# A change to a kernel

A Trainium2 kernel in raw Bass. Each change is traced through the code before it is run; then its result is given, and at the end why.

## The inputs

From the reference program:

~~~python
D_MODEL = 1024
BATCH = 1
SEQ = 1024
DEPTH = 1
GRID_W = 64
CTX_LEN = 256
HEAD_DIM = 64
N_Q_HEADS = 12
N_KV_HEADS = 4
Q_PER_KV = N_Q_HEADS // N_KV_HEADS
ATTN_WIDTH = N_Q_HEADS * HEAD_DIM
KV_WIDTH = N_KV_HEADS * HEAD_DIM
N_FOURIER_GROUPS = 4
FOURIER_GROUP_DIM = 64
FOURIER_WIDTH = N_FOURIER_GROUPS * FOURIER_GROUP_DIM
MIX_WIDTH = FOURIER_WIDTH + ATTN_WIDTH
IN_WIDTH = FOURIER_WIDTH + ATTN_WIDTH + 2 * KV_WIDTH
Q_BLOCK = 128
ROPE_BASE = 10000.0
N_EXPERTS = 16
EC_CAPACITY_FACTOR = 2
D_EXPERT = 2048
N_MOD = 6
NORM_EPS = 1e-6
kernel_name = "hymba_fnet_gqa_ec_moe_dit"
_drawn_inputs = setup_inputs
def setup_inputs(seed: int = 0) -> dict:
    key = jax.random.key(seed)
    ks = jax.random.split(key, 20)
    f32 = jnp.float32
    nrm = lambda k, shp, s: jax.random.normal(k, shp, f32) * s
    return {
        "x": nrm(ks[0], (BATCH, SEQ, D_MODEL), 1.0),
        "c": nrm(ks[1], (BATCH, D_MODEL), 1.0),
        "ctx": nrm(ks[2], (BATCH, CTX_LEN, D_MODEL), 1.0),
        "c_ctx": nrm(ks[3], (D_MODEL,), 1.0),
        "w_mod": nrm(ks[4], (DEPTH, D_MODEL, N_MOD * D_MODEL), 0.5 * D_MODEL ** -0.5),
        "b_mod": nrm(ks[5], (DEPTH, N_MOD * D_MODEL), 0.02),
        "norm_mix_g": 1.0 + nrm(ks[6], (DEPTH, D_MODEL), 0.1),
        "norm_ffn_g": 1.0 + nrm(ks[7], (DEPTH, D_MODEL), 0.1),
        "w_in": nrm(ks[8], (DEPTH, D_MODEL, IN_WIDTH), D_MODEL ** -0.5),
        "w_four": nrm(ks[9], (DEPTH, N_FOURIER_GROUPS, FOURIER_GROUP_DIM, FOURIER_GROUP_DIM), FOURIER_GROUP_DIM ** -0.5),
        "q_norm_g": 1.0 + nrm(ks[10], (DEPTH, HEAD_DIM), 0.1),
        "k_norm_g": 1.0 + nrm(ks[11], (DEPTH, HEAD_DIM), 0.1),
        "w_out": nrm(ks[12], (DEPTH, MIX_WIDTH, D_MODEL), MIX_WIDTH ** -0.5),
        "w_router": nrm(ks[13], (DEPTH, D_MODEL, N_EXPERTS), D_MODEL ** -0.5),
        "w_gate": nrm(ks[14], (DEPTH, N_EXPERTS, D_MODEL, D_EXPERT), D_MODEL ** -0.5),
        "w_up": nrm(ks[15], (DEPTH, N_EXPERTS, D_MODEL, D_EXPERT), D_MODEL ** -0.5),
        "w_down": nrm(ks[16], (DEPTH, N_EXPERTS, D_EXPERT, D_MODEL), D_EXPERT ** -0.5),
        "final_norm_g": 1.0 + nrm(ks[17], (D_MODEL,), 0.1),
    }
def setup_inputs(seed=0):
    import zlib
    import numpy as np
    out = dict(_drawn_inputs(seed))
    spreads = {}
    factors = {'ctx': 8.0,
     'c_ctx': 3.504,
     'b_mod': 4.156,
     'norm_mix_g': 4.409,
     'norm_ffn_g': 3.05,
     'q_norm_g': 8.0,
     'k_norm_g': 8.0}
    for name, (base, spread) in spreads.items():
        noise = np.random.default_rng([zlib.crc32(name.encode()), seed]).standard_normal(out[name].shape)
        drawn = base * np.exp(spread * noise) if base else spread * noise
        out[name] = __import__('jax').numpy.asarray(drawn.astype(out[name].dtype))
    for name, factor in factors.items():
        out[name] = (out[name] * factor).astype(out[name].dtype)
    return out
~~~

## The kernel

This version passes the check below. Parts that the changes do not touch are left out, as marked.

~~~python
from contextlib import ExitStack
import numpy as np
import concourse.bass as bass
from concourse import mybir
P = 128
D = 1024
N = 1024
L = 256
HD = 64
NQ, NKV = 12, 4
REP = NQ // NKV
FG, FD = 4, 64
# ... lines 13 to 15 left out
QK = QW + KW
NH = NQ + NKV
E = 16
# ... lines 19 to 23 left out
KD = D // P
TL, TC = N // P, L // P
TS = TL + TC
# ... lines 27 to 29 left out
UM = 256
# ... lines 31 to 36 left out
AX = mybir.AxisListType.X
INPUTS = ["x", "c", "ctx", "c_ctx", "b_mod", "norm_mix_g", "norm_ffn_g", "w_four",
          "q_norm_g", "k_norm_g", "w_out", "w_router", "final_norm_g"]
def constants():
    n, m = np.arange(N // 2)[:, None], np.arange(N // 2)[None, :]
    m = np.concatenate([m[:, 0::2], m[:, 1::2]], 1)
    turn = 2 * np.pi * ((n * m) % N) / N
# ... lines 44 to 52 left out
    half = HD // 4
# ... lines 54 to 67 left out
def build(nc, a, out):
# ... lines 69 to 71 left out
    def sem(name):
        return ctx.enter_context(nc.semaphore(name))
    def sb(name, shape, dt=F32, where=ctx):
        return where.enter_context(nc.sbuf_tensor(name, shape, dt))
# ... lines 76 to 78 left out
    w_mod, w_in = a["w_mod"], a["w_in"]
    def row(v):
        return v.partition_broadcast(P)
    q_d = dram("q_scratch", [TL, NQ, HD, 2 * P], F32)
    mod_d = dram("mod_scratch", [4 * D], F32)
    h2_d = dram("h2_scratch", [N, D], F32)
    acc_d = dram("acc_scratch", [N, D], F32)
    with ctx:
        psum = ctx.enter_context(nc.psum_tensor("banks", [P, 8, 512], F32))
        ident = sb("ident", [P, P])
        ones = sb("ones", [P, P])
        G1, SH2, SC2, G2 = range(4)
# ... lines 91 to 95 left out
        unit_in = nc_phase_a(nc, sem, a, psum, ident, ones, eps_c, ks, vs, f_tok, q_d, mod_d, x_d, ctx_d, w_mod, w_in)
        y_t = sb("y_t", [P, 2, N], F32, K)
        rows = ctx.enter_context(nc.sbuf_tensor("rows", [P, 4, D], F32, side="right"))
        aff = ctx.enter_context(nc.sbuf_tensor("aff", [E, N], F32, side="right"))
        nc_phase_b(nc, ctx, sem, sb, a, K, psum, ident, ones, rows, aff, eps_c, ks, vs, f_tok, y_t,
                   q_d, mod_d, h2_d, acc_d, x_d)
        K.close()
        nc_phase_m(nc, ctx, sem, sb, a, psum, ident, rows, aff, eps_c, h2_d, acc_d, out_d, unit_in)
def after(eng, sem_, v):
    if not (isinstance(v, int) and v <= 0):
        eng.wait_ge(sem_, v)
def nc_phase_a(nc, sem, a, psum, ident, ones, eps_c, ks, vs, f_tok, q_d, mod_d, x_d, ctx_d, w_mod, w_in):
    KB = 1024
    base = (nc.sbuf_base + 63) // 64 * 64
    def at(name, shape, dt, off):
        return nc.alloc_sbuf_tensor_at(name, shape, dt, offset=base + off)
    NCH = IN // UC
    CW = KD * UC
    HALF_UNIT = KD * UM // 2
    RING = 3
# ... lines 116 to 118 left out
    h_hi = [at(f"a_h_hi{i}", [P, KD, P], F32R, (96 + 4 * i) * KB) for i in range(2)]
    h_lo = [at(f"a_h_lo{i}", [P, KD, P], F32R, (104 + 4 * i) * KB) for i in range(2)]
    h_f = [at(f"a_h_f{i}", [P, KD, P], F32, (104 + 4 * i) * KB) for i in range(2)]
    prj = at("a_prj", [P, QK], F32, 112 * KB)
    qkn = at("a_qkn", [P, QK], F32, 116 * KB)
    ring = [at(f"a_ring{i}", [P, HALF_UNIT], F32, (120 + 4 * i) * KB) for i in range(RING)]
    xt = at("a_xt", [P, D], F32, 132 * KB)
    sq = at("a_sq", [P, QK], F32, 136 * KB)
# ... lines 127 to 134 stand in the diff
    c_sig = at("a_c_sig", [P, KD, 2], F32, small + 1024)
    bg_col = at("a_bg_col", [P, 3 * KD], F32, small + 1088)
    mod_col = at("a_mod_col", [P, 2, 2, KD], F32, small + 1184)
    stat = at("a_stat", [P, 2, 4], F32, small + 1312)
    ss = at("a_ss", [P, 4, NH], F32, small + 1344)
    bm_col, g_col = bg_col[:, 0:2 * KD], bg_col[:, 2 * KD:3 * KD]
    slot_at = (16, 24, 0, 8, 96, 104, 112, 120)
    slot = [at(f"a_slot{i}", [P, KD, UM], F32, o * KB) for i, o in enumerate(slot_at)]
    s = {n: sem("a_" + n) for n in (
# ... lines 144 to 156 stand in the diff
    def qt_count(n):
# ... lines 158 to 165 stand in the diff
            for r, v in ((0, a["c"].rearrange("b (k p) -> (b k) p", p=P)), (KD, a["c_ctx"].rearrange("(k p) -> k p", p=P)),
                         (2 * KD, a["b_mod"][0][0:2 * D].rearrange("(k p) -> k p", p=P)),
                         (4 * KD, a["norm_mix_g"][0].rearrange("(k p) -> k p", p=P))):
                sp.dma_start(vec[r:r + v.shape[0], :], v).then_inc(s["small_in"], 16)
            for u in range(NC_UNITS):
                sp.dma_start(slot[u][:, :, :].rearrange("p k n -> p (k n)"), w_mod[u]).then_inc(unit_in[u], 16)
            for c in (2, 1, 0):
                sp.dma_start(w_raw[:, c, :, :].rearrange("p k n -> p (k n)"), w_in[c]).then_inc(w_raw_in[c], 16)
                if c == 2:
# ... lines 175 to 188 stand in the diff
                    rows_ = slice(par * HD, (par + 1) * HD)
                    if lat(n):
                        sp.dma_start(q_d[n - TC].rearrange("(j b) d n -> b d j n", b=2)[par],
                                     qst[rows_, 0:6, :, :].rearrange("p j a n -> p j (a n)").bitcast(F32)).then_inc(s["q_out"], 16)
# ... lines 193 to 205 stand in the diff
        def _(pool):
            pool.memset(ident[:, :], 0.0).then_inc(s["pool_order"], 1)
            pool.memset(ones[:, :], 1.0)
            pool.memset(eps_c[:, 0:1], -0.5)
            pool.memset(eps_c[:, 1:2], EPS * D)
            pool.wait_ge(s["pool_order"], 1)
            pool.affine_select(out=ident[:, :], in_=ident[:, :], compare_op=ALU.not_equal, fill=1.0,
# ... lines 213 to 216 left out
            def rstd(n):
                st = stat[:, n % 2, :]
                pool.wait_ge(s["ss_done"], n + 1)
                pool.tensor_tensor(st[:, 1:2], st[:, 0:1], eps_c[:, 1:2], ALU.add).then_inc(s["mean_done"], 1)
                pool.wait_ge(s["mean_done"], n + 1)
                pool.tensor_tensor(st[:, 2:3], st[:, 1:2], eps_c[:, 0:1], ALU.pow).then_inc(s["rstd_done"], 1)
            def squares(n):
                c0 = 0 if lat(n) else QW
                pool.wait_ge(s["ev2"], n + 1)
                after(pool, s["rope_done"], n)
                pool.tensor_tensor(sq[:, c0:QK], prj[:, c0:QK], prj[:, c0:QK], ALU.mult).then_inc(s["sq_done"], 1)
            def rstd16(n):
                h0 = 0 if lat(n) else NQ
                pool.wait_ge(s["ss16_done"], n + 1)
# ... lines 231 to 255 stand in the diff
                after(act, s["xT_done"], 2 * n)
                act.dma_start(xt[:, :], ctx_d[n] if n < TC else x_d[n - TC]).then_inc(s["x_in"], 16)
# ... lines 258 to 264 stand in the diff
            def turn(n, half):
                j = 0 if lat(n) else 1
                act.wait_ge(s["xT_done"], 2 * n + half + 1)
                if half == 0:
                    after(act, s["pj2"], n - 1)
                    if n == 0:
                        act.wait_ge(s["cols_done"], 2)
                for k in range(4 * half, 4 * half + 4):
                    i = act.activation(h_f[n % 2][:, k, :], psum[:, XT + half, k % 4 * P:(k % 4 + 1) * P], ACT.Identity,
                                       scale=mod_col[:, 0, j, k:k + 1], bias=mod_col[:, 1, j, k:k + 1])
                i.then_inc(s["hf_done"], 1)
            def high(n):
                act.wait_ge(s["hf_done"], 2 * n + 2)
                act.activation(h_hi[n % 2][:, :, :], h_f[n % 2][:, :, :], ACT.Copy).then_inc(s["hh_done"], 1)
# ... lines 279 to 285 stand in the diff
                act.wait_ge(s["pj1"], n - TC + 1)
                after(act, s["g_done"], n)
                after(act, s["sq_done"], n)
                act.activation(prj[:, 256:768], psum[:, PJ + 1, :], ACT.Copy).then_inc(s["ev1"], 1)
            def out0(n):
                act.wait_ge(s["pj0"], n - TC + 1)
                act.activation(f_tok[:, n - TC, :], psum[:, PJ, 0:FW], ACT.Copy)
                act.activation(prj[:, 0:256], psum[:, PJ, FW:UC], ACT.Copy).then_inc(s["ev0"], 1)
            def out2(n):
# ... lines 295 to 298 left out
                act.activation(prj[:, QW:QK], psum[:, PJ + 2, 0:KW], ACT.Copy)
                act.activation(vs[:, n, :, 0, :], psum[:, PJ + 2, KW:2 * KW].rearrange("p (h d) -> p h d", d=HD), ACT.Copy).then_inc(s["ev2"], 1)
            def queries(n):
                after(act, s["k_out"], 64 * n)
                after(act, s["q_out"], 32 * (n - TC))
                for b in range(0 if lat(n) else 1, 2):
                    c0 = 0 if lat(n) or b == 0 else 2 * P
# ... lines 306 to 345 stand in the diff
                    out0(n)
                if n + 1 < TS:
                    turn(n + 1, 1)
# ... lines 349 to 357 stand in the diff
        def _(dve):
            order = [0]
            def link(ins):
                order[0] += 1
                ins.then_inc(s["dve_order"], 1)
                dve.wait_ge(s["dve_order"], order[0])
            def hv(ap):
                return ap.rearrange("p (h d) -> p h d", d=HD)
            def weights(c, half):
                dve.wait_ge(s["wh_done"], w_parts(c) + half + 1)
                k = slice(4 * half, 4 * half + 4)
                dve.tensor_tensor(w_lo[:, c, k, :], w_raw[:, c, k, :], w_hi[:, c, k, :].bitcast(F32), ALU.subtract).then_inc(s["wl_done"], 1)
            def low(n):
                dve.wait_ge(s["hh_done"], n + 1)
                dve.tensor_tensor(h_lo[n % 2][:, :, :], h_f[n % 2][:, :, :], h_hi[n % 2][:, :, :].bitcast(F32), ALU.subtract).then_inc(s["hl_done"], 1)
# ... lines 373 to 375 left out
            def scaled(n):
# ... lines 377 to 381 left out
                dve.tensor_tensor(hv(qkn[:, QW:QK]), hv(prj[:, QW:QK]),
                                  g_qk[:, 1, :].unsqueeze(1).broadcast_to([P, NKV, HD]), ALU.mult).then_inc(s["g_done"], 1)
            def sums(n):
                c0, h0 = (0, 0) if lat(n) else (QW, NQ)
                dve.wait_ge(s["sq_done"], n + 1)
                dve.tensor_reduce(ss[:, 0, h0:NH], hv(sq[:, c0:QK]), AX, ALU.add).then_inc(s["ss16_done"], 1)
            def rotate(n):
                c0, h0 = (0, 0) if lat(n) else (QW, NQ)
                dve.wait_ge(s["rstd16_done"], n + 1)
                ins = dve.tensor_tensor(hv(qkn[:, c0:QK]), hv(qkn[:, c0:QK]),
                                        ss[:, 0, h0:NH].unsqueeze(2).broadcast_to([P, NH - h0, HD]), ALU.mult)
                if not lat(n):
                    ins.then_inc(s["rope_done"], 1)
# ... lines 395 to 401 left out
                for half in range(2):
                    tab = rope[:, 1, t, :].rearrange("p (g s d) -> p g s d", g=2, s=2)[:, :, half, :]
                    ins = dve.tensor_tensor(r5[:, :, :, half, :], q5[:, :, :, 1 - half, :],
                                            tab.unsqueeze(1).broadcast_to([P, NH, 2, HD // 4]), ALU.mult)
                link(ins)
                link(dve.tensor_tensor(hv(qkn[:, :]), hv(qkn[:, :]), rope[:, 0, t, :].unsqueeze(1).broadcast_to([P, NH, HD]), ALU.mult))
                dve.tensor_tensor(qkn[:, :], qkn[:, :], sq[:, :], ALU.add).then_inc(s["rope_done"], 1)
            def queries(n):
                for b in range(0 if lat(n) else 1, 2):
                    c0 = 0 if lat(n) or b == 0 else 2 * P
                    dve.wait_ge(s["qhi_done"], qt_count(n) + (b + 1 if lat(n) else 1))
# ... lines 413 to 438 stand in the diff
            cols = psum[:, 7, 0:4 * KD].rearrange("p (m k j) -> p m j k", k=KD, j=2)
            for j in range(2):
                dve.tensor_tensor(mod_col[:, 1, j, :], cols[:, 0, j, :], bg_col[:, 0:KD], ALU.add)
                link(dve.tensor_tensor(mod_col[:, 0, j, :], cols[:, 1, j, :], bg_col[:, KD:2 * KD], ALU.add))
# ... lines 443 to 470 stand in the diff
        def _(pe):
            pe.wait_ge(s["ident_done"], 1)
            pe.wait_ge(s["small_in"], 16 * 4)
            pe.transpose(psum[:, 6, 0:5 * KD], vec[:, :], ident[0:5 * KD, 0:5 * KD]).then_inc(s["vec_t"], 1)
            pe.wait_ge(s["silu_done"], 1)
            def turn(n, half):
                pe.wait_ge(s["xn_done"], n + 1)
                after(pe, s["hf_done"], 2 * (n - 1) + half + 1 if n > 0 else 0)
                for k in range(4 * half, 4 * half + 4):
                    i = pe.transpose(psum[:, XT + half, k % 4 * P:(k % 4 + 1) * P], xt[:, k * P:(k + 1) * P], ident[:, :])
                i.then_inc(s["xT_done"], 1)
            def project(n, c):
                if c == 2 and not lat(n) or c == 1:
                    pe.wait_ge(s["hl_done"], n + 1)
                free, v = {0: ("ev0", n - TC), 1: ("ev1", n - TC), 2: ("v_done", n)}[c]
                after(pe, s[free], v)
# ... lines 487 to 493 stand in the diff
                                      stop=(k == KD - 1 and x_ is h_lo))
                i.then_inc(s[f"pj{c}"], 1)
            def queries(n):
                pe.wait_ge(s["rope_done"], n + 1)
                after(pe, s["qlo_done"], qt_count(n))
                if n == 0:
                    pe.wait_ge(s["silu_done"], 1)
                    pe.wait_ge(s["cols_done"], 2)
                for b in range(0 if lat(n) else 1, 2):
# ... lines 503 to 528 stand in the diff
                    turn(n + 1, 0)
# ... lines 530 to 547 stand in the diff
               q_d, mod_d, h2_d, acc_d, x_d):
    G1, SH2, SC2, G2 = range(4)
    F = ExitStack()
    TH, HB = TL // 2, HALF // 2
# ... lines 552 to 558 left out
    s = {n: sem("f_" + n) for n in ("wf_zero", "chan_in", "pm_done", "ab_mm", "ab_done", "g_mm", "g_done", "mid_done", "y_mm", "y_done")}
    dft_in = [sem(f"f_dft_in{i}") for i in range(4)]
    with nc.Block() as block:
# ... lines 562 to 567 left out
        def _(dve):
            for b, op in ((0, ALU.add), (1, ALU.subtract)):
                dve.tensor_tensor(pm[:, b, :, :], f_tok[:, 0:TH, :], f_tok[:, TH:TL, :], op).then_inc(s["pm_done"], 1)
# ... lines 571 to 582 left out
        def _(act):
# ... lines 584 to 588 left out
            for i in range(2):
                for c in range(2):
                    act.wait_ge(s["g_mm"], 2 * i + c + 1)
                    act.activation(gt[:, c, i, i:HALF], psum[:, 2 * c + i, i:HALF], ACT.Copy).then_inc(s["g_done"], 1)
                    if i == 1:
                        act.activation(mid[:, c:c + 1], psum[:, 2 * c + 1, 0:1], ACT.Copy).then_inc(s["mid_done"], 1)
            for c in range(2):
                act.wait_ge(s["y_mm"], 3 * c + 1)
                act.activation(y_t[:, c, 0:HALF].rearrange("p (j b) -> p b j", b=2),
                               psum[:, 2 * c, :].rearrange("p (b j) -> p b j", b=2), ACT.Copy).then_inc(s["y_done"], 1)
# ... lines 599 to 627 left out
    B = ExitStack()
# ... lines 629 to 643 left out
    xr = sb("xr", [P, D], F32, B)
    x2 = sb("x2", [P, D], F32, B)
    h2 = sb("h2", [P, D], F32, B)
    junk2 = sb("junk2", [P, D], F32, B)
    h2t = sb("h2t", [P, KD, P], F32, B)
    st2 = sb("st2", [P, 4], F32, B)
    lg = sb("lg", [P, 4, E], F32, B)
    s = {n: sem("b_" + n) for n in (
# ... lines 652 to 658 stand in the diff
    NS = NCH * NQ
    KT = TS
    NT = KT * NKV
    PTB, OB, MB = 4, 6, 7
    MISC0 = 2
    def misc(t, j):
        return j if isinstance(t, int) and t == 0 else MISC0 + 10 * (t - 1) + j
# ... lines 666 to 696 left out
    with nc.Block() as block:
        @block.sync
        def _(sp):
            def queries(t):
                for g in range(NKV):
                    if not (isinstance(t, int) and t == 0):
                        sp.wait_ge(s["s_done"], NS * (t - 1) + NCH * REP * (g + 1))
                    src = q_d[t][REP * g:REP * (g + 1)].rearrange("h d n -> d h n")
                    for r in range(2):
                        sp.dma_start(qt[r * HD:(r + 1) * HD, REP * g:REP * (g + 1), :, :].rearrange("p h a n -> p h (a n)").bitcast(F32),
# ... lines 707 to 713 stand in the diff
                half = (g % 2) * HD
                sp.dma_start(wout[half:half + HD, 3 * (g // 2):3 * (g // 2) + REP, :],
                             wo[FW + g * REP * HD:FW + (g + 1) * REP * HD, :].rearrange("(r p) n -> p r n", p=HD)).then_inc(s["w_in"], 16)
            sp.dma_start(wout[:, 6:8, :], wo[0:FW, :].rearrange("(k p) n -> p k n", p=P)).then_inc(s["w_in"], 16)
            def step(t, prev, cur):
# ... lines 719 to 724 stand in the diff
                    sp.dma_start(acc_d.rearrange("(t p) d -> t p d", p=P)[t - 1], x2[:, :]).then_inc(s["x2_out"], 16)
                    sp.wait_ge(s["h2b"], t)
                    sp.dma_start(h2_d.rearrange("(t p) d -> t p d", p=P)[t - 1], h2[:, :]).then_inc(s["h2_out"], 16)
            schedule(step, sp)
            sp.wait_ge(s["x2_out"], 16 * TL)
            sp.wait_ge(s["h2_out"], 16 * TL)
        @block.gpsimd
        def _(pool):
            def step(t, prev, cur):
# ... lines 734 to 738 left out
                for i in range(NQ):
                    if i in fl:
# ... lines 741 to 745 left out
                        pool.tensor_tensor(mix[h, 3 * (g // 2):3 * (g // 2) + REP, :].rearrange("p r n -> p (r n)"),
                                           osum[h, :], rbc[h, :], ALU.mult).then_inc(s["mix_done"], 1)
                        pool.wait_ge(s["mix_done"], G + 1)
                    if prev and i == 8:
                        pool.wait_ge(s["h2a"], t)
                        pool.tensor_tensor(h2[:, :], h2[:, :], rows[:, SH2, :], ALU.add).then_inc(s["h2b"], 1)
                    if i % REP == 0 and behind(t, i, prev, cur):
# ... lines 753 to 758 left out
                        pool.tensor_tensor(diag[g % 2][:, :, :], ident[:, :].unsqueeze(1).broadcast_to([P, REP, P]),
                                           rden[:, REP * g:REP * g + REP].unsqueeze(2).broadcast_to([P, REP, P]), ALU.mult).then_inc(s["diag_done"], 1)
                    if prev and i == 6:
                        pool.wait_ge(s["ss_done"], t)
# ... lines 763 to 769 stand in the diff
            schedule(step, pool)
        @block.scalar
        def _(act):
            def step(t, prev, cur):
                use = use_numbers(prev, cur)
                fl = flushes(prev, cur)
                for i in range(NQ):
                    its = items(i, prev, cur)
                    ex = behind(t, i, prev, cur)
                    for c in range(NCH + 1):
                        if ex and c < NCH:
# ... lines 781 to 787 left out
                            act.activation(pr[(h // 3 % 2) * 3 + h % 3][:, lo:hi], psum[:, (NCH * h + c) % 4, 0:hi - lo], ACT.Exp,
                                           bias=nb[:, h:h + 1], scale=SCALE, accum_out=den[:, h, c:c + 1]).then_inc(s["exp_done"], 1)
                        if c == 0 and i in fl:
# ... lines 791 to 793 left out
                            if fl[i] % 2 == 0:
                                act.activation(oth[0:HD, :], psum[HD:P, OB, 0:REP * P], ACT.Copy).then_inc(s["oth_done"], 1)
                            else:
                                act.activation(oth[HD:P, :], psum[0:HD, OB, 0:REP * P], ACT.Copy).then_inc(s["oth_done"], 1)
                        if c < len(its):
# ... lines 799 to 803 left out
                            act.activation(pth[:, k % 4, :], psum[:, PTB + k % 2, 0:REP * P], ACT.Copy).then_inc(s["hi_done"], 1)
                        if c == 0 and i in fl:
                            act.wait_ge(s["misc_mm"], misc(t, use[f"R{i}"]) + 1)
                            after(act, s["mix_done"], G)
                            act.activation(rbc[:, :], psum[:, MB, 0:REP * P], ACT.Copy).then_inc(s["misc_free"], 1)
                    if prev and i == 8:
                        act.wait_ge(s["misc_mm"], misc(t, use["HT0"]) + 1)
                        after(act, s["neg_done"], t - 1)
                        act.activation(h2t[:, 0:4, :].rearrange("p k n -> p (k n)"), psum[:, MB, :], ACT.Copy).then_inc(s["misc_free"], 1)
                    if prev and i == 9:
                        act.wait_ge(s["misc_mm"], misc(t, use["HT1"]) + 1)
                        act.activation(h2t[:, 4:8, :].rearrange("p k n -> p (k n)"), psum[:, MB, :], ACT.Copy).then_inc(s["misc_free"], 1)
                    if prev and i == 6:
                        act.wait_ge(s["x2_done"], 2 * t)
                        after(act, s["rstd_done"], t - 1)
                        act.activation(junk2[:, :], x2[:, :], ACT.Square, accum_out=st2[:, 0:1]).then_inc(s["ss_done"], 1)
                    if prev and i == 10:
                        act.wait_ge(s["neg_done"], t)
                        act.activation(lg[:, 1, :], psum[:, MB, 0:E], ACT.Exp, bias=st2[:, 3:4], scale=1.0,
                                       accum_out=lg[:, 2, 0:1]).then_inc(s["lexp"], 1)
# ... lines 824 to 828 left out
        def _(dve):
            def step(t, prev, cur):
# ... lines 831 to 839 left out
                for i in range(NQ):
                    its = items(i, prev, cur)
                    for c in range(NCH + 1):
                        if cur and c < NCH:
                            lo, hi = CH[c]
                            dve.wait_ge(s["s_done"], NS * t + NCH * i + c + 1)
                            ins = dve.tensor_reduce(mx[:, i, c:c + 1], psum[:, (NCH * i + c) % 4, 0:hi - lo], AX, ALU.max)
# ... lines 847 to 862 left out
                    if i % REP == 0 and behind(t, i, prev, cur):
# ... lines 864 to 867 left out
                        ins = dve.tensor_reduce(den[:, hs, 3], den[:, hs, 0:3], AX, ALU.add)
# ... lines 869 to 901 left out
        def _(pe):
            def step(t, prev, cur):
                use = use_numbers(prev, cur)
                fl = flushes(prev, cur)
                def times(k):
# ... lines 907 to 913 left out
                    ins = pe.matmul(psum[:, OB, 0:REP * P], v, ptl[:, k % 4, :], start=False, stop=(kt == KT - 1))
# ... lines 915 to 917 left out
                for i in range(NQ):
                    its = items(i, prev, cur)
                    for c in range(NCH + 1):
# ... lines 921 to 934 left out
                        if c < len(its):
# ... lines 936 to 942 left out
                            for r in range(REP):
                                ins = pe.transpose(psum[:, PTB + k % 2, r * P:(r + 1) * P],
# ... lines 945 to 954 left out
                    if prev and i in (4, 5):
# ... lines 956 to 961 left out
                        for k in range(KD):
                            ins = pe.matmul(psum[:, MB, :], mix[:, k, :], wout[:, k, j * 512:(j + 1) * 512],
                                            start=(k == 0), stop=(k == KD - 1))
                        ins.then_inc(s["misc_mm"], 1)
                    if prev and i in (8, 9):
# ... lines 967 to 969 left out
                        for k in range(4):
                            ins = pe.transpose(psum[:, MB, k * P:(k + 1) * P], h2[:, (4 * j + k) * P:(4 * j + k + 1) * P], ident[:, :])
                        ins.then_inc(s["misc_mm"], 1)
                    if prev and i == 10:
                        misc_free("RT")
                        for k in range(KD):
                            ins = pe.matmul(psum[:, MB, 0:E], h2t[:, k, :], wrt[:, k, :], start=(k == 0), stop=(k == KD - 1))
# ... lines 977 to 982 left out
def nc_phase_m(nc, ctx, sem, sb, a, psum, ident, rows, aff, eps_c, h2_d, acc_d, out_d, unit_in):
    G1, SH2, SC2, G2 = range(4)
# ... lines 985 to 1036 left out
    with nc.Block() as block:
        @block.sync
        def _(sp):
            def load(e, j, w, c):
                st = NJ * e + j
                if w < 2:
                    after(sp, s["lo_done"], 4 * (st - 1) + 2 * w + c + 1 if not isinstance(st, int) or st > 0 else 0)
                else:
                    after(sp, s["d_lo_done"], NK * (st - 1) + 2 * c + 2 if not isinstance(st, int) or st > 0 else 0)
                sp.dma_start(raw[w][c][:, :], w_exp[e][j, w, c]).then_inc(raw_in[w][c], 16)
# ... lines 1047 to 1103 left out
                pool.tensor_tensor(fst[:, t, 2:3], fst[:, t, 1:2], eps_c[:, 0:1], ALU.pow).then_inc(s["rstd"], 1)
        @block.scalar
        def _(act):
# ... lines 1107 to 1124 left out
            def turn(e, j):
                st = NJ * e + j
                act.wait_ge(s["ht_mm"], st + 1)
                after(act, s["down_mm"], NK * st)
                act.activation(h_hi[:, :, :].rearrange("p k n -> p (k n)"), psum[:, HB, :], ACT.Copy).then_inc(s["ht_done"], 1)
# ... lines 1130 to 1168 left out
        def _(dve):
# ... lines 1170 to 1185 left out
            dve.tensor_tensor(gcol[:, :], merge[:, 0, :], b_v, ALU.max).then_inc(s["cols_done"], 1)
# ... lines 1187 to 1191 left out
            dve.tensor_tensor(icol[:, :], merge[:, 4, :], merge[:, 2, :], ALU.add).then_inc(s["cols_done"], 1)
# ... lines 1193 to 1208 left out
            def turn(e, j):
                st = NJ * e + j
                dve.wait_ge(s["ht_done"], st + 1)
                dve.tensor_tensor(h_lo[:, :, :].rearrange("p k n -> p (k n)"), psum[:, HB, :],
                                  h_hi[:, :, :].bitcast(F32).rearrange("p k n -> p (k n)"), ALU.subtract).then_inc(s["h_lo_done"], 1)
# ... lines 1214 to 1258 left out
        def _(pe):
# ... lines 1260 to 1292 left out
            def turn(e, j):
                st = NJ * e + j
                pe.wait_ge(s["hid_done"], st + 1)
                after(pe, s["h_lo_done"], st)
                if isinstance(e, int) and e == 0 and j == 0:
                    pe.wait_ge(s["x_b"], 2)
                for k in range(NK):
                    i = pe.transpose(psum[:, HB, k * P:(k + 1) * P], hid[:, k * P:(k + 1) * P], ident[:, :])
                i.then_inc(s["ht_mm"], 1)
# ... lines 1302 to 1344 left out
~~~

## The check

Each version is built for the chip and then run in the instruction-level simulator with its race detector on. The run must end, and the outputs must be finite and agree with the reference within bounds. A version can fail by a data race, a semaphore race, a deadlock, NaN or inf, wrong values, a read of memory that it has not written, or a refusal by the build. The simulator fills memory that was never written with NaN and refuses most reads of bytes that still belong to an earlier tile. The race detector takes semaphore waits and drains, with what follows from them, as order. Queue order serves between TensorE's matmuls and transposes, except in the row-tile case below; on another engine it does not order a compute instruction's write after an earlier compute instruction's read, whatever the distance. It also counts as data races, when nothing orders them, two engines on one PSUM bank and 32-partition quadrant, reads included; two matmuls from different row tiles of one tiling mode into one bank and quadrant; and two Pool instructions in which different Q7 cores both read or both write the same 16 partitions, the cores being counted from each operand's start partition. A wait on an engine's compute instruction covers its earlier compute instructions. Most reads of SBUF or PSUM bytes last written under another tensor's name are refused, padding included.

## Change 1, to the kernel above

~~~diff
--- before.py
+++ after.py
@@ -127,8 +127,9 @@
     rope = at("a_rope", [P, 2, TL, HD], F32, 140 * KB)
     qst = at("a_qst", [P, 8, 2, P], F32R, 144 * KB)
     c_rows = at("a_c_rows", [2, 2 * D], F32, 144 * KB)
-    acc = [at(f"a_acc{i}", [P, UM], F32, (152 + i) * KB) for i in range(2)]
-    junk = at("a_junk", [P, D], mybir.dt.bfloat16, 154 * KB)
+    acc = at("a_acc", [P, 2, UM], F32, 152 * KB)
+    mrow = at("a_mrow", [1, 2 * UM], F32, 154 * KB)
+    first_acc = [at(f"a_first{i}", [P, 2, UM], F32, o * KB) for i, o in enumerate((136, 138, 152))]
     small = 156 * KB
     g_qk = at("a_g_qk", [P, 2, HD], F32, small)
     vec = at("a_vec", [5 * KD, P], F32, small + 512)
@@ -144,13 +145,12 @@
         "ident_done", "small_in", "kv_tab", "rope_in", "vec_t", "silu_done", "c_row_done", "c_col_done", "cols_done", "unit_used",
         "wh_done", "wl_done", "x_in", "ss_done", "mean_done", "rstd_done", "xn_done", "xT_done", "hf_done", "hh_done", "hl_done",
         "pj0", "pj1", "pj2", "ev0", "ev1", "ev2", "sq_done", "v_done", "g_done", "ss16_done", "eps_done", "rstd16_done", "rope_done",
-        "qt_done", "qhi_done", "qlo_done", "q_out", "k_out", "mod_used", "row_mm", "row_ev", "preset",
+        "qt_done", "qhi_done", "qlo_done", "q_out", "k_out", "mod_used", "row_mm", "row_ev", "row_out", "first_used",
         "dve_order", "pool_order")}
     unit_in = [sem(f"a_unit_in{i}") for i in range(8)]
     w_raw_in = [sem(f"a_w_raw_in{i}") for i in range(NCH)]
     ring_in = [sem(f"a_ring_in{i}") for i in range(RING)]
     NC_UNITS, NR_UNITS = 2 * D // UM, 4 * D // UM
-    row_out_done = [sem(f"a_row_out{i}") for i in range(2)]
     XT, PJ, QT, MB = 0, 2, 5, 7
     def lat(n):
         return n >= TC
@@ -158,8 +158,8 @@
         return min(n, TC) + 2 * max(n - TC, 0)
     def w_parts(c):
         return 2 * (2, 1, 0).index(c)
-    def units_of(n):
-        return (2 * (n - TC), 2 * (n - TC) + 1) if lat(n) else ()
+    ON_DVE = (2, 5, 7)
+    ON_PE = tuple(u for u in range(NC_UNITS) if u not in ON_DVE)
     with nc.Block() as block:
         @block.sync
         def _(sp):
@@ -175,14 +175,16 @@
                     sp.dma_start(g_qk[:, 0, :], a["q_norm_g"][0].partition_broadcast(P)).then_inc(s["kv_tab"], 16)
                     sp.dma_start(g_qk[:, 1, :], a["k_norm_g"][0].partition_broadcast(P)).then_inc(s["kv_tab"], 16)
             sp.dma_start(rope[:, :, :, :].rearrange("p a t d -> p (a t d)"), a["rope"]).then_inc(s["rope_in"], 16)
-            sp.dma_start(mod_d, a["b_mod"][0][2 * D:6 * D]).then_inc(s["preset"], 16)
             def load(i):
                 if i < RING:
-                    sp.wait_ge(s["unit_used"], NC_UNITS)
+                    sp.wait_ge(s["unit_used"], len(ON_PE))
                 else:
                     sp.wait_ge(s["mod_used"], i - RING + 1)
-                half = w_mod[NC_UNITS + i // 2][:, i % 2 * HALF_UNIT:(i % 2 + 1) * HALF_UNIT]
-                sp.dma_start(ring[i % RING][:, :], half).then_inc(ring_in[i % RING], 16)
+                u, half = 2 * (i // 4) + i % 2, i // 2 % 2
+                sp.dma_start(ring[i % RING][:, :], w_mod[NC_UNITS + u][:, half * HALF_UNIT:(half + 1) * HALF_UNIT]).then_inc(ring_in[i % RING], 16)
+            def row_store(n):
+                sp.wait_ge(s["row_ev"], n + 1)
+                sp.dma_start(mod_d[n * 2 * UM:(n + 1) * 2 * UM].unsqueeze(0), mrow[:, :]).then_inc(s["row_out"], 16)
             def store(n):
                 sp.wait_ge(s["qlo_done"], qt_count(n + 1))
                 for par in range(2):
@@ -193,13 +195,15 @@
                     for h in range(2):
                         sp.dma_start(ks[h * HD:(h + 1) * HD, par:NKV:2, n * P:(n + 1) * P].bitcast(F32), qst[rows_, 6:8, h, :].bitcast(F32)).then_inc(s["k_out"], 16)
             for n in range(TS + 2):
-                units = units_of(n) if n < TS else ()
-                for i in range(2 * units[0], 2 * units[0] + 3) if units else ():
-                    load(i)
+                for i in range(3) if TC <= n < TS else ():
+                    load(4 * (n - TC) + i)
+                if TC < n <= TS:
+                    row_store(n - 1 - TC)
                 if n >= 2:
                     store(n - 2)
-                if units:
-                    load(2 * units[0] + 3)
+                if TC <= n < TS:
+                    load(4 * (n - TC) + 3)
+            sp.wait_ge(s["row_out"], 16 * TL)
             sp.wait_ge(s["q_out"], 32 * TL)
             sp.wait_ge(s["k_out"], 64 * TS)
         @block.gpsimd
@@ -231,25 +235,14 @@
                 pool.tensor_tensor(ss[:, 1, h0:NH], ss[:, 0, h0:NH], ss[:, 3, h0:NH], ALU.add).then_inc(s["eps_done"], 1)
                 pool.wait_ge(s["eps_done"], n + 2)
                 pool.tensor_tensor(ss[:, 0, h0:NH], ss[:, 1, h0:NH], ss[:, 2, h0:NH], ALU.pow).then_inc(s["rstd16_done"], 1)
-            def row_out(u):
-                if u == 0:
-                    pool.wait_ge(s["preset"], 16)
-                pool.wait_ge(s["row_ev"], u + 1)
-                pool.dma_start(mod_d[u * UM:(u + 1) * UM].unsqueeze(0), acc[u % 2][0:1, :], accum_op=ALU.add).then_inc(row_out_done[u % 2], 16)
             rstd(0)
+            rstd(1)
             for n in range(TS + 1):
-                if n + 1 < TS:
+                if 1 < n + 1 < TS:
                     rstd(n + 1)
                 if n >= 1:
                     squares(n - 1)
                     rstd16(n - 1)
-                    for u in units_of(n - 1)[1:]:
-                        row_out(u)
-                if n < TS:
-                    for u in units_of(n)[:1]:
-                        row_out(u)
-            for i in range(2):
-                pool.wait_ge(row_out_done[i], 16 * NR_UNITS // 2)
         @block.scalar
         def _(act):
             def load_x(n):
@@ -258,7 +251,8 @@
             def square(n):
                 act.wait_ge(s["x_in"], 16 * (n + 1))
                 after(act, s["xn_done"], n - 1)
-                act.activation(junk[:, :], xt[:, :], ACT.Square, accum_out=stat[:, n % 2, 0:1]).then_inc(s["ss_done"], 1)
+                after(act, s["hf_done"], 2 * n if n != 1 else 0)
+                act.activation(psum[:, XT:XT + 2, :].rearrange("p a n -> p (a n)"), xt[:, :], ACT.Square, accum_out=stat[:, n % 2, 0:1]).then_inc(s["ss_done"], 1)
             def normal(n):
                 act.wait_ge(s["rstd_done"], n + 1)
                 act.activation(xt[:, :], xt[:, :], ACT.Identity, scale=stat[:, n % 2, 2:3]).then_inc(s["xn_done"], 1)
@@ -279,7 +273,7 @@
             def weights(c, half):
                 act.wait_ge(w_raw_in[c], 16)
                 if c < 2:
-                    act.wait_ge(s["unit_used"], 2 if c == 1 else 4)
+                    act.wait_ge(s["cols_done"], 2)
                 k = slice(4 * half, 4 * half + 4)
                 act.activation(w_hi[:, c, k, :], w_raw[:, c, k, :], ACT.Copy).then_inc(s["wh_done"], 1)
             def out1(n):
@@ -306,40 +300,51 @@
                     act.wait_ge(s["qt_done"], qt_count(n) + (b + 1 if lat(n) else 1))
                     act.activation(qst[:, 4 * b + c0 // P:4 * b + 4, 0, :],
                                    psum[:, QT + b, c0:].rearrange("p (h n) -> p h n", n=P), ACT.Copy).then_inc(s["qhi_done"], 1)
-            def row(u):
-                act.wait_ge(s["row_mm"], u + 1)
-                act.activation(acc[u % 2][0:1, :], psum[0:1, MB, 0:UM], ACT.Copy).then_inc(s["row_ev"], 1)
+            def row(n):
+                act.wait_ge(s["row_mm"], n + 1)
+                after(act, s["row_out"], 16 * n)
+                act.activation(mrow[:, :], psum[0:1, MB, :], ACT.Copy).then_inc(s["row_ev"], 1)
             load_x(0)
             act.wait_ge(s["vec_t"], 1)
             act.activation(c_sig[:, :, :].rearrange("p k j -> p j k"),
                            psum[:, 6, 0:2 * KD].rearrange("p (j k) -> p j k", k=KD), ACT.Silu).then_inc(s["silu_done"], 1)
             square(0)
             normal(0)
-            for u in range(NC_UNITS):
-                act.wait_ge(s["unit_used"], u + 1)
-                act.activation(c_rows[:, u * UM:(u + 1) * UM], psum[0:2, 2 + u % 2, 0:UM], ACT.Copy).then_inc(s["c_row_done"], 1)
-                if u >= NC_UNITS - 2:
-                    weights(2, u - NC_UNITS + 2)
+            for i, u in enumerate(ON_PE):
+                act.wait_ge(s["unit_used"], i + 1)
+                act.activation(c_rows[:, i * UM:(i + 1) * UM], psum[0:2, 2 + i % 2, 0:UM], ACT.Copy).then_inc(s["c_row_done"], 1)
+                if i == 1:
+                    load_x(1)
+            weights(2, 0)
+            weights(2, 1)
             turn(0, 0)
             turn(0, 1)
             high(0)
-            load_x(1)
             square(1)
+            normal(1)
+            weights(1, 0)
+            weights(1, 1)
             for n in range(TS + 2):
-                if 1 <= n <= TS:
+                if n == 0:
+                    turn(1, 0)
+                    turn(1, 1)
+                    load_x(2)
+                    high(1)
+                    square(2)
+                    continue
+                if n <= TS:
                     out2(n - 1)
+                if TC < n <= TS:
+                    row(n - 1 - TC)
                 if n + 1 < TS:
                     normal(n + 1)
                 if n >= 2:
                     queries(n - 2)
-                if n < TC:
-                    for half in range(2):
-                        weights(1 - n, half)
+                if n == 1:
+                    weights(0, 0)
+                    weights(0, 1)
                 if n < TS and lat(n):
                     out1(n)
-                if 1 <= n <= TS:
-                    for u in units_of(n - 1)[1:]:
-                        row(u)
                 if n + 1 < TS:
                     turn(n + 1, 0)
                 if n < TS and lat(n):
@@ -349,9 +354,6 @@
                     if n + 2 < TS:
                         load_x(n + 2)
                     high(n + 1)
-                if n < TS:
-                    for u in units_of(n)[:1]:
-                        row(u)
                 if n + 2 < TS:
                     square(n + 2)
         @block.vector
@@ -413,26 +415,46 @@
                     j = slice(4 * b + c0 // P, 4 * b + 4)
                     dve.tensor_tensor(qst[:, j, 1, :], psum[:, QT + b, c0:].rearrange("p (h n) -> p h n", n=P),
                                       qst[:, j, 0, :].bitcast(F32), ALU.subtract).then_inc(s["qlo_done"], 1)
-            def modulation(u, half):
-                i = 2 * u + half
-                dve.wait_ge(ring_in[i % RING], 16 * (i // RING + 1))
+            def weigh(dst, w, c, last, fresh):
+                if last:
+                    dve.wait_ge(*last)
+                if fresh:
+                    return dve.tensor_scalar(dst, w, c, None, ALU.mult)
+                return dve.scalar_tensor_tensor(out=dst, in0=w, scalar=c, in1=dst, op0=ALU.mult, op1=ALU.add)
+            def first_unit(i, u):
+                last = [None, None]
+                dve.wait_ge(unit_in[u], 16)
+                for k in range(KD):
+                    for j in range(2):
+                        ins = weigh(first_acc[i][:, j, :], slot[u][:, k, :], c_sig[:, k, j:j + 1], last[j], k == 0)
+                        if k == KD - 1 and j == 1:
+                            ins.then_inc(s["first_used"], 1)
+                        else:
+                            order[0] += 1
+                            ins.then_inc(s["dve_order"], 1)
+                            last[j] = (s["dve_order"], order[0])
+            def modulation(n, half):
+                i0 = 4 * n + 2 * half
+                last = [(s["mod_used"], i0 - 1), (s["mod_used"], i0)] if half else [None, None]
                 if half == 0:
-                    after(dve, row_out_done[u % 2], 16 * (u // 2))
-                else:
-                    dve.wait_ge(s["mod_used"], i)
+                    after(dve, s["row_mm"], n)
                 for k in range(4):
-                    w = ring[i % RING][:, k * UM:(k + 1) * UM]
-                    c = c_sig[:, 4 * half + k, 0:1]
-                    if half == 0 and k == 0:
-                        ins = dve.tensor_scalar(acc[u % 2][:, :], w, c, None, ALU.mult)
-                    else:
-                        ins = dve.scalar_tensor_tensor(out=acc[u % 2][:, :], in0=w, scalar=c, in1=acc[u % 2][:, :], op0=ALU.mult, op1=ALU.add)
-                    if k < 3:
-                        link(ins)
-                ins.then_inc(s["mod_used"], 1)
+                    for x in range(2):
+                        slot_ = (i0 + x) % RING
+                        if k == 0:
+                            dve.wait_ge(ring_in[slot_], 16 * ((i0 + x) // RING + 1))
+                        ins = weigh(acc[:, x, :], ring[slot_][:, k * UM:(k + 1) * UM], c_sig[:, 4 * half + k, 0:1], last[x], half == 0 and k == 0)
+                        if k == 3:
+                            ins.then_inc(s["mod_used"], 1)
+                        else:
+                            order[0] += 1
+                            ins.then_inc(s["dve_order"], 1)
+                            last[x] = (s["dve_order"], order[0])
             dve.wait_ge(s["silu_done"], 1)
             link(dve.tensor_copy(bg_col[:, :], psum[:, 6, 2 * KD:5 * KD]))
             link(dve.tensor_scalar(g_col, g_col, ROOT, None, ALU.mult))
+            for i, u in enumerate(ON_DVE):
+                first_unit(i, u)
             for half in range(2):
                 weights(2, half)
             dve.wait_ge(s["c_col_done"], 1)
@@ -443,28 +465,27 @@
                 dve.scalar_tensor_tensor(out=mod_col[:, 0, j, :], in0=mod_col[:, 0, j, :], scalar=1.0,
                                          in1=g_col, op0=ALU.add, op1=ALU.mult).then_inc(s["cols_done"], 1)
             low(0)
-            for n in range(TS + 2):
-                if 1 <= n <= TS:
+            weights(1, 0)
+            weights(1, 1)
+            low(1)
+            for n in range(1, TS + 2):
+                if n <= TS:
                     values(n - 1)
                 if n >= 2:
                     queries(n - 2)
-                if 1 <= n <= TS:
+                if n <= TS:
                     scaled(n - 1)
-                units = units_of(n) if n < TS else ()
-                for u in units[:1]:
-                    modulation(u, 0)
-                    modulation(u, 1)
-                if 1 <= n <= TS:
+                if TC <= n < TS:
+                    modulation(n - TC, 0)
+                if n <= TS:
                     sums(n - 1)
-                for u in units[1:]:
-                    modulation(u, 0)
-                if 1 <= n <= TS:
+                if n == 1:
+                    weights(0, 0)
+                    weights(0, 1)
+                if TC <= n < TS:
+                    modulation(n - TC, 1)
+                if n <= TS:
                     rotate(n - 1)
-                for u in units[1:]:
-                    modulation(u, 1)
-                if n < TC:
-                    for half in range(2):
-                        weights(1 - n, half)
                 if n + 1 < TS:
                     low(n + 1)
         @block.tensor
@@ -487,7 +508,7 @@
                 if n == (0 if c == 2 else TC):
                     pe.wait_ge(s["wl_done"], w_parts(c) + 2)
                     if c == 2:
-                        pe.wait_ge(s["c_row_done"], NC_UNITS)
+                        pe.wait_ge(s["c_row_done"], len(ON_PE))
                 for k in range(KD):
                     for x_, w_ in ((h_hi, w_hi), (h_hi, w_lo), (h_lo, w_hi)):
                         i = pe.matmul(psum[:, PJ + c, :], x_[n % 2][:, k, :], w_[:, c, k, :], start=(k == 0 and x_ is h_hi and w_ is w_hi),
@@ -503,26 +524,34 @@
                     for k in range(0 if lat(n) else 2, 4):
                         i = pe.transpose(psum[:, QT + b, k * P:(k + 1) * P], qkn[:, (4 * b + k) * P:(4 * b + k + 1) * P], ident[:, :])
                     i.then_inc(s["qt_done"], 1)
-            def row(u):
-                pe.wait_ge(s["mod_used"], 2 * u + 2)
-                if u > 0:
-                    pe.wait_ge(s["row_ev"], u)
+            def row(n):
+                pe.wait_ge(s["mod_used"], 4 * n + 4)
+                if n > 0:
+                    pe.wait_ge(s["row_ev"], n)
                 else:
                     pe.wait_ge(s["cols_done"], 2)
-                pe.matmul(psum[0:1, MB, 0:UM], ones[:, 0:1], acc[u % 2][:, :], start=True, stop=True).then_inc(s["row_mm"], 1)
-            for u in range(NC_UNITS):
-                if u == 1:
+                pe.matmul(psum[0:1, MB, :], ones[:, 0:1], acc[:, :, :].rearrange("p a n -> p (a n)"), start=True, stop=True).then_inc(s["row_mm"], 1)
+            for i, u in enumerate(ON_PE):
+                if i == 1:
                     turn(0, 0)
                     turn(0, 1)
                 pe.wait_ge(unit_in[u], 16)
-                after(pe, s["c_row_done"], u - 1)
+                after(pe, s["c_row_done"], i - 1)
                 for k in range(KD):
-                    i = pe.matmul(psum[0:2, 2 + u % 2, 0:UM], c_sig[:, k, :], slot[u][:, k, :], start=(k == 0), stop=(k == KD - 1))
-                i.then_inc(s["unit_used"], 1)
-            pe.wait_ge(s["c_row_done"], NC_UNITS)
-            for b in range(2 * KD):
-                i = pe.transpose(psum[:, 7, 2 * b:2 * b + 2], c_rows[:, b * P:(b + 1) * P], ident[0:2, 0:2])
-            i.then_inc(s["c_col_done"], 1)
+                    m = pe.matmul(psum[0:2, 2 + i % 2, 0:UM], c_sig[:, k, :], slot[u][:, k, :], start=(k == 0), stop=(k == KD - 1))
+                m.then_inc(s["unit_used"], 1)
+            for i, u in enumerate(ON_DVE):
+                pe.wait_ge(s["first_used"], i + 1)
+                for h in range(2):
+                    for j in range(2):
+                        b = 2 * u + h
+                        pe.matmul(psum[:, 7, 2 * b + j:2 * b + j + 1], first_acc[i][:, j, h * P:(h + 1) * P], ones[:, 0:1], start=True, stop=True)
+            pe.wait_ge(s["c_row_done"], len(ON_PE))
+            for i, u in enumerate(ON_PE):
+                for h in range(2):
+                    b = 2 * u + h
+                    m = pe.transpose(psum[:, 7, 2 * b:2 * b + 2], c_rows[:, (2 * i + h) * P:(2 * i + h + 1) * P], ident[0:2, 0:2])
+            m.then_inc(s["c_col_done"], 1)
             for n in range(TS):
                 if not lat(n):
                     project(n, 2)
@@ -530,18 +559,15 @@
                     turn(n + 1, 1)
                 else:
                     project(n, 1)
-                    for u in units_of(n - 1)[1:]:
-                        row(u)
                     if n + 1 < TS:
                         turn(n + 1, 0)
                     project(n, 0)
                     if n + 1 < TS:
                         turn(n + 1, 1)
-                    row(units_of(n)[0])
                     project(n, 2)
+                    row(n - TC)
                 if n >= 1:
                     queries(n - 1)
-            row(NR_UNITS - 1)
             queries(TS - 1)
     return unit_in
 def nc_phase_b(nc, ctx, sem, sb, a, K, psum, ident, ones, rows, aff, eps_c, ks, vs, f_tok, y_t,
@@ -652,7 +678,7 @@
         "w_in", "s_done", "nb_done", "exp_done", "t_done", "hi_done", "lo_done", "pv_done", "osum_done",
         "rden_done", "diag_done", "misc_mm", "misc_free", "oth_done", "mix_done", "ymix_done", "x_in",
         "x2_done", "ss_done", "rstd_done", "mean", "h2a", "h2b", "h2_out", "x2_out", "neg_done", "lexp",
-        "dve_order", "op_sum", "rows_in", "scale_done", "rows_done")}
+        "dve_order", "op_sum", "rows_in", "bias_done", "scale_done", "rows_done")}
     q_in = [sem(f"b_q_in{g}") for g in range(NKV)]
     CH = [(0, 512), (512, 1024), (1024, KEYS)]
     NCH = len(CH)
@@ -707,7 +733,9 @@
                                      src).then_inc(q_in[g], 16)
             queries(0)
             sp.dma_start(rows[:, :, :].rearrange("p a d -> p (a d)"), mod_d.partition_broadcast(P)).then_inc(s["rows_in"], 16)
-            sp.dma_start(x2[:, :], a["norm_ffn_g"][0].partition_broadcast(P)).then_inc(s["rows_in"], 16)
+            for dst, v in ((h2[:, :], a["b_mod"][0][2 * D:3 * D]), (junk2[:, :], a["b_mod"][0][3 * D:4 * D]), (h2t[:, :, :].rearrange("p k n -> p (k n)"), a["b_mod"][0][4 * D:5 * D]),
+                           (xr[:, :], a["b_mod"][0][5 * D:6 * D]), (x2[:, :], a["norm_ffn_g"][0])):
+                sp.dma_start(dst, v.partition_broadcast(P)).then_inc(s["rows_in"], 16)
             sp.dma_start(wrt[:, :, :], a["w_router"][0].rearrange("(k p) e -> p k e", p=P)).then_inc(s["w_in"], 16)
             wo = a["w_out"][0]
             for g in range(NKV):
@@ -719,6 +747,8 @@
                 if cur and prev:
                     queries(t)
                 if prev:
+                    if isinstance(t, int) and t == 1:
+                        sp.wait_ge(s["rows_done"], 1)
                     after(sp, s["x2_done"], (t - 1) * 2)
                     sp.dma_start(xr[:, :], x_d[t - 1]).then_inc(s["x_in"], 16)
                     sp.wait_ge(s["x2_done"], t * 2)
@@ -763,7 +793,10 @@
                         pool.tensor_tensor(st2[:, 1:2], st2[:, 0:1], eps_c[:, 1:2], ALU.add).then_inc(s["mean"], 1)
                         pool.wait_ge(s["mean"], t)
                         pool.tensor_tensor(st2[:, 2:3], st2[:, 1:2], eps_c[:, 0:1], ALU.pow).then_inc(s["rstd_done"], 1)
-            pool.wait_ge(s["rows_in"], 32)
+            pool.wait_ge(s["rows_in"], 16 * 6)
+            for i, tmp in ((G1, h2[:, :]), (SH2, junk2[:, :]), (SC2, h2t[:, :, :].rearrange("p k n -> p (k n)")), (G2, xr[:, :])):
+                pool.tensor_tensor(rows[:, i, :], rows[:, i, :], tmp, ALU.add).then_inc(s["bias_done"], 1)
+            pool.wait_ge(s["bias_done"], 4)
             pool.tensor_scalar(rows[:, SC2, :], rows[:, SC2, :], 1.0, ROOT, ALU.add, ALU.mult).then_inc(s["scale_done"], 1)
             pool.wait_ge(s["scale_done"], 1)
             pool.tensor_tensor(rows[:, SC2, :], rows[:, SC2, :], x2[:, :], ALU.mult).then_inc(s["rows_done"], 1)
~~~

### Trace

1. The diff, hunk by hunk.
- Buffers: `acc` becomes one [P, 2, UM] tile at 152 KB. `mrow` (1 row, 2 KB) is at 154 KB where `junk` was. `first_acc` is at 136, 138 and 152 KB.
- Semaphores: `preset` and `row_out_done` go; `row_out` and `first_used` come.
- `ON_DVE = (2, 5, 7)`, `ON_PE = (0, 1, 3, 4, 6)`; `units_of` is removed.
- SP: the first ring loads wait for `unit_used` 5 instead of 8, the unit index is interleaved, and `row_store` is new.
- Pool: the accumulating DMAs are removed and `rstd(1)` is hoisted.
- ACT: `square` writes PSUM banks 0 and 1, `weights` waits for `cols_done`, `row` copies 512 columns, and the opening is reordered.
- DVE: `first_unit` and a two-chain `modulation` are new, with a new order.
- PE: five units go by matmul, three by column sums into bank 7; `row` is 512 wide.
- Phase B: four `b_mod` rows are loaded into `h2`, `junk2`, `h2t` and `xr`, and Pool adds them to `rows`; `bias_done` is new.

2. Addresses. `slot_at = (16, 24, 0, 8, 96, 104, 112, 120)` and a slot is 8*256*4 = 8 KB, so `slot[2]` is 0..8 KB, `slot[5]` is 104..112 KB and `slot[7]` is 120..128 KB. `ring[i]` is at 120 + 4i KB with 1024*4 = 4 KB each. So `ring[0]` and `ring[1]` together are exactly `slot[7]`. `first_acc[0]` and `[1]` fill `sq` (136..140 KB); `first_acc[2]` fills `acc` (152..154 KB). `mrow` ends at 156 KB, where `small` starts.

3. Who used to release `slot[7]`? The old `load(i < RING)` waited for `unit_used` at `NC_UNITS` = 8, which covered the PE matmuls of all eight units. The new line is `sp.wait_ge(s["unit_used"], len(ON_PE))`, value 5. The increments come from `m.then_inc(s["unit_used"], 1)` after units 0, 1, 3, 4, 6. None comes from unit 7, which DVE reads in `first_unit(2, 7)` and which signals `first_used`.

4. Does SP meet another wait before `load(0)`? Its order is: four small loads, eight unit loads, the `w_in` chunks with the `g_qk` loads, rope, then the loop. At n = 0 and n = 1 with TC = 2, `for i in range(3) if TC <= n < TS else ()` is empty, `row_store` needs n > 2 and `store` needs n >= 2. At n = 2, `load(0)` and `load(1)` come before `store(0)`. The only wait ahead of them is `unit_used` 5.

5. Does `unit_used` 5 imply DVE progress through a chain? Before the matmuls of unit 6, PE waits for `ident_done`, `small_in`, `silu_done`, `xn_done` 1, `unit_in` of 0, 1, 3, 4, 6 and `c_row_done` 3. `c_row_done` is ACT after `unit_used`. `xn_done` 1 is ACT after Pool's `rstd(0)`, which follows `ss_done` from ACT's `square(0)`. `silu_done` is ACT after PE's `vec_t`. PE's first wait for `first_used` stands after the whole `ON_PE` loop. DVE appears nowhere in the chain.

6. Consequence at `slot[7]`. DVE waits `unit_in[7]` 16 and reads 0..8 KB of the slot in 16 instructions, after doing units 2 and 5. `load(0)` writes 120..124 KB and `load(1)` 124..128 KB with only unit 6's matmul behind them. Nothing orders these writes against DVE's reads. Nor has anyone on that chain waited for `unit_in[7]`, so the DMA that fills `slot[7]` is itself unordered against the ring DMAs. Both issue from SP, but the Trainium skill's DMA page says that two DMAs through the same engine are not ordered and only the completion semaphore orders them. This is a data race by the waits, whatever the timing.

7. Other DVE slots. Is `slot[2]` overwritten by `w_hi` too early? The old per-chunk waits place chunks 1 and 0 over slots 0 to 3. The new `act.wait_ge(s["cols_done"], 2)` is met by DVE after its `first_unit` calls and after `c_col_done` from PE; closed. `slot[5]` lies under `h_f` and `h_lo`; ACT's `turn(0, 0)` also waits for `cols_done` 2, and `turn(1, 0)` follows it; closed.

8. `first_acc` reuse. Pool's first write of `sq` waits for `ev2`, hence for `pj2`, a PE matmul behind the column sums; a wait on an engine's compute instruction covers its earlier compute instructions. `modulation(0, 0)` writes `acc` after DVE's own wait for `c_col_done`, again behind PE's reads. Both close.

9. The `first_unit` chains. For each j, k = 0 is a fresh multiply and each later step waits on its own `last[j]`. The final j = 0 instruction carries `dve_order`, and the final j = 1 one carries `first_used`; a wait on the latter covers the earlier one. `order[0]` counts 15 per unit, matching the increments.

10. Bank 7 columns. Unit u writes columns 4u..4u+3 as 2b + j with b = 2u + h. The transposes of `c_rows` block 2i + h write 2b and 2b + 1. All 32 columns are filled. The `start=True` matmuls clear bits and not data, as the Trainium skill's PSUM page says, and no group accumulates across them; closed.

11. `square` into banks 0 and 1. `square(1)` has no `hf_done` argument, but `high(0)` already waited for `hf_done` 2 on ACT. `square(2)` waits for 4, after `turn(1, 1)`. The last, `square(9)`, waits for 18, after `turn(8, 1)`. PE's next turn waits for `xn_done`, which follows that square on ACT. The output has 1024 fp32 per partition, a 4-byte dtype and under the 4K free limit.

12. Modulation counts. n = 0: loads 0..2 precede load 3, which needs `mod_used` 1. Half 0 consumes 0 and 1, half 1 consumes 2 and 3. For n = 3, half 1 has i0 = 14, and `last` is 13 and 14, the two increments of half 0. n = 7 ends at `mod_used` 32, and PE waits for 4*7+4 = 32. Unit order `2*(i//4) + i%2` with half `i//2%2` matches columns 2n and 2n+1. `mrow` is guarded by `row_out` 16n, and SP drains 128.

13. Opening order for a cycle. ACT's `load_x(1)` needs `xT_done` 2; PE issues `turn(0, *)` before its second unit, and ACT asks after `unit_used` 2. Pool's `rstd(1)` needs `square(1)`, which needs nothing from Pool beyond `rstd(0)`. No cycle appears.

14. Phase B. Six DMAs give `rows_in` 96, and Pool waits for `16 * 6`. `bias_done` 4 precedes the scale. SP waits for `rows_done` before overwriting `xr`; later writes of `x2`, `h2`, `junk2` and `h2t` descend from that load. Nothing fails in the printed lines.

15. Weighing. One fault stands, present on every schedule: the ring loads over `slot[7]`, gated by `unit_used` 5, are unordered with DVE's reads of that slot and with the slot's own load. The intended data may often survive by timing, yet the detector goes by waits. The forecast is a data race in phase A, before any output exists.

Verdict before the run: it fails with a data race (chance of passing: 4 in 100).

### Result

The version failed with a data race.

~~~text
RaceCondition: Single-core race (core 0)
WRITE(a_ring0_60) without proper synchronization with prior op READ(a_slot7_87) which is DVE instruction #36, but this WRITE is only synchronized with DVE instructions through #0. The current op is SDMA packets on HWDGE queue of SP (qSPDynamicHW) engines 0,1,2,3,4,5,6,7,8,9,10,11,12,13,14,15 (#18 on engine 0).
Prior Instruction I-848 : DVE TensorScalarPtr out=[dt.float32@a_first2_72_set+256:[[512, 128], [1, 256]]] in=[dt.float32@a_slot7_87_set:[[2048, 128], [1, 256]], dt.float32@a_c_sig_75_set+1:[[16, 128], [1, 1]]] op0=AluOpType.mult reverse0=False op1=AluOpType.bypass reverse1=False apply_transpose=False is_tensor_scalar_addr=False is_scalar_tensor_tensor=False is_tensor_tensor_scan=False negate_second_output=False  update:S[a_dve_order]++1
Current Instruction I-110 :  SP DMACopy wait:S[a_unit_used]>=5 out=[dt.float32@a_ring0_60_set:[[1024, 128], [1, 1024]]] in=[dt.float32@in_w_mod_set+2097152:[[2048, 128], [1, 1024]]] queue=qSPDynamicHW mode=Copy oob_is_err=True cce_op=AluOpType.bypass single_packet=False ant_dge_precooked=True  update:S[a_ring_in0]+=16
~~~

## Trying a fix

Steps 3 to 6 found it: `a_ring0` (I-110, SP, waiting only for `a_unit_used` >= 5) overwrites `a_slot7` that DVE's I-848 reads into `a_first2`. The repair adds the missing `first_used` wait, value 3, before the ring loads.

~~~diff
--- before.py
+++ after.py
@@ -179,4 +179,5 @@
                 if i < RING:
                     sp.wait_ge(s["unit_used"], len(ON_PE))
+                    sp.wait_ge(s["first_used"], len(ON_DVE))
                 else:
                     sp.wait_ge(s["mod_used"], i - RING + 1)
~~~

The third `first_used` ends unit 7, so it covers DVE's earlier reads and, through `unit_in[7]`, the slot's load. DVE needs no ring load to get there, so no cycle arises. Ring 0 and ring 1 are the only overlaps. A hidden second fault is the main risk: whether `t == 1` in phase B reaches `step` as an integer rests on the left-out `schedule`, and otherwise `xr` would be unguarded. Chance of passing: 83 in 100.

The patched version passed the check.

The run confirms the forecast: no cycle arises and no second fault shows in the simulator; the patched version was not run on a chip. The patch cures the fault and keeps the whole change. It gives up only the overlap of the first ring loads with DVE's work on units 2, 5 and 7. The forecast's doubt about `t == 1` rests on the left-out `schedule`; the check found no race there.

## Why change 1 failed

The deciding rule is that a semaphore wait orders a write only behind the work that its count stands for and what is itself ordered before that work. The code and the message give it, and the Trainium skill's overview agrees: engines synchronize only through semaphores. Before the change every unit went through PE, so the wait for `NC_UNITS` covered `slot[7]`. On a chip (not run) early ring data could replace unit 7's weights and spoil the modulation columns, depending on timing.

The trace in hindsight. The trace's forecast was right, and steps 3 to 6 decided it. The recounted numbers hold: 15 `dve_order` increments per unit, `hf_done` 18 for `square(9)`, `mod_used` 32, `row_out` 128, `rows_in` 96. Step 7 placed chunks 1 and 0 by inference, since the `w_raw` and `w_hi` addresses are left out; step 8 inferred the wait for `pj2` in `out2`, whose first lines are left out, and step 14 also leaned on left-out lines. The check of the patched version reports no fault at any of these places in the simulator. The unordered fill of `slot[7]` in step 6 was not reported by the run; the added wait orders it too, through DVE's wait for `unit_in[7]`. "May often survive by timing" in step 15 is a guess, not run.

To carry over. When part of the work on a shared buffer moves to another engine, check each reuse of its bytes, under whatever name, and check that the wait guarding it is ordered behind the new reader, through that reader's own semaphore or a chain of waits as `cols_done` gives for `slot[2]`, and does not merely count a smaller total of the old one.
